# A change to a kernel

A Trainium2 kernel in raw Bass. Each change is traced through the code before it is run; then its result is given, and at the end why.

## The inputs

From the reference program:

~~~python
D_MODEL = 1024
BATCH = 1
SEQ = 1024
DEPTH = 1
DEC_BATCH = 8
DEC_SEQ = 8
PAST_LEN = 1024
PAGE_SIZE = 128
D_MIX = D_MODEL
HEAD_DIM = 64
H_GLA = (3 * D_MIX) // (8 * HEAD_DIM)
GLA_DK = HEAD_DIM // 2
GLA_DV = HEAD_DIM
GLA_LR = 16
GLA_GATE_NORM = 16.0
GLA_CHUNK = 64
GLA_W = H_GLA * GLA_DV
POOL_WIDTH = D_MIX // 4
POOL_WINDOWS = (2, 4, 8, 16)
POOL_GROUP = POOL_WIDTH // 4
POOL_HIST = 16 - 1
H_FOX = (3 * D_MIX) // (8 * HEAD_DIM)
FOX_W = H_FOX * HEAD_DIM
Q_BLOCK = 128
N_META = 16
EPS = 1e-6
SPLIT_SIZES = (H_GLA * GLA_DK, H_GLA * GLA_DK, GLA_W, GLA_LR, GLA_W,
               POOL_WIDTH, POOL_WIDTH,
               FOX_W, FOX_W, FOX_W, H_FOX, FOX_W)
D_IN = sum(SPLIT_SIZES)
SPLIT_IDX = tuple(sum(SPLIT_SIZES[:i + 1]) for i in range(len(SPLIT_SIZES) - 1))
kernel_name = "hymba_gla_pool_fox_step"
_drawn_inputs = setup_inputs
def setup_inputs(seed: int = 0) -> dict:
    key = jax.random.key(seed)
    ks = jax.random.split(key, 24)
    n_pages = PAST_LEN // PAGE_SIZE
    n_used = DEC_BATCH * n_pages
    n_phys = (n_used * 5) // 4
    nrm = jax.random.normal
    page_table = jax.random.permutation(ks[0], n_phys)[:n_used].reshape(DEC_BATCH, n_pages).astype(jnp.int32)
    fox_bias_base = jnp.linspace(1.0, 4.0, H_FOX)[None, :]
    return {
        "x_prompt": nrm(ks[1], (BATCH, SEQ, D_MODEL), jnp.float32),
        "x_sample": nrm(ks[2], (DEC_BATCH, DEC_SEQ, D_MODEL), jnp.float32),
        "cache_fox_k": nrm(ks[3], (DEPTH, n_phys, PAGE_SIZE, H_FOX, HEAD_DIM), jnp.float32),
        "cache_fox_v": nrm(ks[4], (DEPTH, n_phys, PAGE_SIZE, H_FOX, HEAD_DIM), jnp.float32),
        "cache_fox_logf": jax.nn.log_sigmoid(2.0 + 0.5 * nrm(ks[5], (DEPTH, n_phys, PAGE_SIZE, H_FOX), jnp.float32)),
        "state_gla": 0.5 * nrm(ks[6], (DEPTH, DEC_BATCH, H_GLA, GLA_DK, GLA_DV), jnp.float32),
        "state_pool": nrm(ks[7], (DEPTH, DEC_BATCH, POOL_HIST, POOL_WIDTH), jnp.float32),
        "page_table": page_table,
        "meta_tokens": nrm(ks[8], (N_META, D_MODEL), jnp.float32),
        "norm_pre": 1.0 + 0.05 * nrm(ks[9], (DEPTH, D_MODEL), jnp.float32),
        "norm_post": 1.0 + 0.05 * nrm(ks[10], (DEPTH, D_MODEL), jnp.float32),
        "w_in": nrm(ks[11], (DEPTH, D_MODEL, D_IN), jnp.float32) * D_MODEL ** -0.5,
        "gla_w_up": nrm(ks[12], (DEPTH, GLA_LR, H_GLA * GLA_DK), jnp.float32) * GLA_LR ** -0.5,
        "gla_b_gate": 0.1 * nrm(ks[13], (DEPTH, H_GLA * GLA_DK), jnp.float32),
        "gla_norm": 1.0 + 0.05 * nrm(ks[14], (DEPTH, GLA_DV), jnp.float32),
        "pool_w": nrm(ks[15], (DEPTH, 4, POOL_GROUP, POOL_GROUP), jnp.float32) * POOL_GROUP ** -0.5,
        "pool_scale": 1.0 + 0.1 * nrm(ks[16], (DEPTH, POOL_WIDTH), jnp.float32),
        "fox_b_f": fox_bias_base + 0.3 * nrm(ks[17], (DEPTH, H_FOX), jnp.float32),
        "w_out": nrm(ks[18], (DEPTH, D_MIX, D_MODEL), jnp.float32) * D_MIX ** -0.5,
    }
def setup_inputs(seed=0):
    import zlib
    import numpy as np
    out = dict(_drawn_inputs(seed))
    spreads = {}
    factors = {'cache_fox_logf': 3.956}
    for name, (base, spread) in spreads.items():
        noise = np.random.default_rng([zlib.crc32(name.encode()), seed]).standard_normal(out[name].shape)
        drawn = base * np.exp(spread * noise) if base else spread * noise
        out[name] = __import__('jax').numpy.asarray(drawn.astype(out[name].dtype))
    for name, factor in factors.items():
        out[name] = (out[name] * factor).astype(out[name].dtype)
    return out
~~~

## The kernel

This version passes the check below. Parts that the changes do not touch are left out, as marked.

~~~python
from contextlib import ExitStack
import concourse.bass as bass
from concourse import mybir
F32 = mybir.dt.float32
F32R = mybir.dt.float32r
BF16 = mybir.dt.bfloat16
I32 = mybir.dt.int32
ALU = mybir.AluOpType
ACT = mybir.ActivationFunctionType
AX = mybir.AxisListType
P = 128
D = 1024
KT = D // P
SEQ, NMETA = 1024, 16
NB, TS = 8, 8
LP = NMETA + SEQ
NS = NB * TS
NT = LP + NS
TH = NT // 3
NTILE = SEQ // P
H, HD = 6, 64
DK, DV = 32, 64
LR = 16
PAGE, NPAGE = 128, 8
PAST = PAGE * NPAGE
HIST = 15
CH = 64
NCH = SEQ // CH
EPS = 1e-6
GATE = 1.0 / 16.0
NEG = -1e30
SLOT = 384
W_GQ, W_GK, W_GV, W_LR, W_GG = 0, 192, 384, 768, 784
W_PV, W_PG, W_FQ, W_FK, W_FV, W_FF, W_FG = 1168, 1424, 1680, 2064, 2448, 2832, 2838
CHUNKS = [[(W_LR, 0, LR), (W_FF, 32, H)]]
# ... lines 36 to 44 left out
C_LF, C_GV, C_PV, C_GKA, C_GQA, C_QKB = 0, 1, 4, 6, 7, 8
C_FK, C_FQ, C_GG, C_PG, C_FG, C_FV = 9, 12, 15, 18, 20, 23
NCHUNK = len(CHUNKS)
GATES = list(range(C_GG, C_FG + 3))
GBLOCKS = [(NMETA + P * j, P) for j in range(NTILE)] + [(LP, NS), (0, NMETA)]
PIECES = [(NMETA, SLOT), (NMETA + SLOT, SLOT), (NMETA + 2 * SLOT, NT - NMETA - 2 * SLOT)]
# ... lines 51 to 71 left out
STEPS = {0: (2, 14), 4: (2, 24), 5: (14, 24), 6: (12, 24), 8: (6, 24), 13: (12, 24)}
SIDE = side_jobs()
def plan():
    units = [(j, p) for j in range(NTILE) for p in range(3)]
    steps = []
    for b in range(NB):
        keys = [("R", ("page_kT", b, g)) for g in range(NPAGE)]
        before = [("R", (k, b - 1)) for k in ("s_probsT_a", "s_probsT_b", "s_attend", "s_outT")] if b else []
        steps += keys[:3] + before[:1] + keys[3:5] + before[1:2] + keys[5:] + before[2:3] + [("S", ("seq", b))] + before[3:]
    tail = [("R", (k, NB - 1)) for k in ("s_probsT_a", "s_probsT_b", "s_attend", "s_outT")]
    last = 3 * SAMPLES_END
    weight = [j + 2 for j, _ in units[1:last]]
    order, given = [], 0
    def post(j, p):
        out = []
        for h in (2 * p, 2 * p + 1):
            out += [("R", ("probsT", j, h, i)) for i in range((j + 4) // 3)]
        return out + [("R", ("attend", j, p))]
    for n, (j, p) in enumerate(units):
        order += [("S", ("fox", j, 2 * p)), ("S", ("fox", j, 2 * p + 1))]
        mine = []
        if 1 <= n < last:
            upto = round(len(steps) * sum(weight[:n]) / sum(weight))
            mine, given = steps[given:upto], upto
        if n == last + 1:
            mine = tail
        behind = post(*units[n - 1]) if n else []
        order += behind[:-1] + mine + behind[-1:]
    order.append(("S", ("proj", NTILE)))
    order += post(*units[-1])
    return order + [("S", ("proj", t)) for t in range(NTILE)]
SAMPLES_END = 6
PLAN = plan()
RING = [k for c in range(NCHUNK) for k in SIDE[c]] + [k for t, k in PLAN if t == "R"]
RI = {k: i for i, k in enumerate(RING)}
SUSERS = [k for t, k in PLAN if t == "S"]
SF = {k: i for i, k in enumerate(SUSERS)}
PROJ = [k[1] for k in SUSERS if k[0] == "proj"]
def slot_of(user):
    if user[0] == "fox":
        return user[2] % 2
    return user[1] % 2 if user[0] == "seq" else PROJ.index(user[1]) % 2
SN = {k: sum(slot_of(x) == slot_of(k) for x in SUSERS[:SF[k]]) for k in SUSERS}
def drains_on_act(key):
    if key[0] == "page_kT":
        return key[2] % 2 == 1
    return key[0] == "probsT" and not (key[2] % 2 and key[3] == (key[1] + 4) // 3 - 1)
UNITS = [k for k in SUSERS if k[0] == "fox"]
UI = {k: i for i, k in enumerate(UNITS)}
def build(nc, a, o):
    with ExitStack() as ctx:
        def sb(name, shape, dt=F32):
            return ctx.enter_context(nc.sbuf_tensor(name, shape, dt))
        def sem(name):
            return ctx.enter_context(nc.semaphore(name))
        YF = sb("YF", [P, 14 * NT])
        Y = YF[:, 0:8 * NT].rearrange("p (s t) -> p s t", t=NT)
        QK = YF[:, 8 * NT:14 * NT].rearrange("p (s t) -> p s t", t=NT)
        xrows = YF[:, 0:9 * D].rearrange("p (t n) -> p t n", n=D)
        VR = sb("VR", [P, 10, 384])
        ident = sb("ident", [P, P])
        identb = sb("identb", [P, P], BF16)
# ... lines 134 to 137 left out
        pick_row = sb("pick_row", [P, H, P], BF16)
        mask_neg = sb("mask_neg", [P, P], BF16)
# ... lines 140 to 143 left out
        negF = sb("negF", [P, LP], BF16)
        small = sb("small", [P, 44])
# ... lines 146 to 148 left out
        pscale = small[:, 11:13]
        eps = small[:, 13:14]
        one = small[:, 14:15]
        ssq = small[:, 15:24]
        nmax = small[:, 24:30]
        rsum = small[:, 30:34]
        rinv = small[:, 34:38]
        zstat = small[:, 38:40]
        head_of = small[:, 40:44]
        bfox = sb("bfox", [H, 1])
        w_up = sb("w_up", [LR, H * DK])
        ebend = sb("ebend", [P, 2, 25])
        gstate = sb("gstate", [P, 3, 2, DV])
        logf_t = sb("logf_t", [P, 9, H])
        f_sum = sb("f_sum", [H, NS])
        f_last = sb("f_last", [H, NB])
        q_odd = sb("q_odd", [P, H * P])
        ptab = sb("ptab", [1, NB * NPAGE], I32)
        pidx = sb("pidx", [NB * NPAGE, 1], I32)
        PS = ctx.enter_context(nc.psum_tensor("PS", [P, 8, 512], F32))
        def stage(*tensors):
            with ExitStack() as s:
                return [s.enter_context(nc.sbuf_tensor(n, d, t)) for n, d, t in tensors]
# ... lines 172 to 175 left out
        _, pagesB, kT, sbias, sprob, q_diag, sprobT0, prob, probT = stage(
            ("RA2", [P, 6 * NT], F32), ("pagesB", [P, 2, NPAGE, 384], F32), ("kT", [P, 2, 3, PAST], F32),
            ("sbias", [96, 2, PAST + TS], F32), ("sprob", [96, 2, PAST + TS], F32),
            ("q_diag", [P, 3, NB, 32], F32), ("sprobT0", [P, NPAGE + 1, H * TS], F32),
            ("prob", [P, 3, LP], F32), ("probT", [P, 2, 9, P], F32))
        wol_a, _, yh0, yl0, wo_raw, xres, zout, woh, wol_b, gpost = stage(
            ("wol_a", [P, 6, D], F32R), ("pad_a", [P, 6 * NT - 6 * D], F32),
            ("yh0", [P, KT, P], F32R), ("yl0", [P, KT, P], F32R), ("wo_raw", [P, 2, D], F32),
            ("xres", [P, D], F32), ("zout", [P, D], F32),
            ("woh", [P, KT, D], F32R), ("wol_b", [P, 2, D], F32R), ("gpost", [P, D], F32))
        _, _, _, yh1, yl1 = stage(
            ("pad_b", [P, 6 * NT], F32), ("pad_c", [P, KT, P], F32), ("pad_d", [P, KT, P], F32),
            ("yh1", [P, KT, P], F32R), ("yl1", [P, KT, P], F32R))
        yh, yl = [yh0, yh1], [yl0, yl1]
        wol = [wol_a[:, k, :] for k in range(6)] + [wol_b[:, k, :] for k in range(2)]
        E = RA[:, :].rearrange("p (s t) -> p s t", t=NT)
# ... lines 192 to 200 left out
        HX = HIST + TS
# ... lines 202 to 216 left out
        at = 2 * NPAGE * 384
# ... lines 218 to 220 left out
        nf_d = nc.dram_tensor("minus_F", [NB, H, PAST + TS], F32, kind="Internal").ap()
# ... lines 222 to 233 left out
        wz = sem("wz")
        sq_done, rms_done, xs_done = sem("sq_done"), sem("rms_done"), sem("xs_done")
        xt_full, xg_done, xhi_done, xlo_done = sem("xt_full"), sem("xg_done"), sem("xhi_done"), sem("xlo_done")
        xlo_dve = sem("xlo_dve")
        whi_done, wlo_done = sem("whi_done"), sem("wlo_done")
        in_full = sem("in_full")
        in_free = [sem("in_free0"), sem("in_free1")]
        ring_full = sem("ring_full")
        ring_free = [sem("ring_free0"), sem("ring_free1")]
        s_full = sem("s_full")
        s_free = [sem("s_free0"), sem("s_free1")]
        act_step, dve_step = sem("act_step"), sem("dve_step")
        abs_done, ln_done, b_done, e_done, kd_sub, kd_exp = (
            sem("abs_done"), sem("ln_done"), sem("b_done"), sem("e_done"), sem("kd_sub"), sem("kd_exp"))
        zf_done, negF_done, page_scanned, fnew_done = sem("zf_done"), sem("negF_done"), sem("page_scanned"), sem("fnew_done")
        kb_moved = sem("kb_moved")
        qheads_done = sem("qheads_done")
        pool_done, kdseq_done, s0_scaled = sem("pool_done"), sem("kdseq_done"), sem("s0_scaled")
        osq_done, orstd_done, o_normed = sem("osq_done"), sem("orstd_done"), sem("o_normed")
        gexp_done, gated = sem("gexp_done"), sem("gated")
        sbias_zero, fprob_done, srows_zero = sem("sbias_zero"), sem("fprob_done"), sem("srows_zero")
        qdiag_zero, qdiag_done = sem("qdiag_zero"), sem("qdiag_done")
        smax_done, sexp_done, sprob_done = sem("smax_done"), sem("sexp_done"), sem("sprob_done")
        fmax_done = sem("fmax_done")
        wohi_done, wolo_done = sem("wohi_done"), sem("wolo_done")
        yhi_done, ylo_done = sem("yhi_done"), sem("ylo_done")
        zstat_done, z_done, y_done = sem("zstat_done"), sem("z_done"), sem("y_done")
        def bank(key):
            return PS[:, 6 + RI[key] % 2, :]
        def ring_take(pe, key):
            if RI[key] >= 2:
                pe.wait_ge(ring_free[RI[key] % 2], RI[key] // 2)
            return bank(key)
        def ring_ready(eng, key):
            eng.wait_ge(ring_full, RI[key] + 1)
            return bank(key)
        def freed(key):
            return ring_free[RI[key] % 2]
        def drained(eng, key):
            eng.wait_ge(ring_free[RI[key] % 2], RI[key] // 2 + 1)
        def chunk_psum(c):
            return PS[:, 3 * (c % 2):3 * (c % 2) + 3, 0:TH]
        def thirds(ap):
            return ap.rearrange("p (a t) -> p a t", t=TH)
        def chunk_stored(eng, c):
            eng.wait_ge(in_free[c % 2], c // 2 + 1)
        def s_slot(user):
            n = slot_of(user)
            return PS[:, 3 * n:3 * n + 3, :].rearrange("p b t -> p (b t)")
        def s_taken(pe, user):
            if SN[user]:
                pe.wait_ge(s_free[slot_of(user)], SN[user])
        def s_emptied(eng, user):
            eng.wait_ge(s_free[slot_of(user)], SN[user] + 1)
        def s_ready(eng, user):
            eng.wait_ge(s_full, SF[user] + 1)
        def head_rows(h):
            return slice(DK * (h % 4), DK * (h % 4) + DK)
        def group_rows(h):
            return slice(0, P) if h < 4 else slice(0, 64)
        def xcols(t):
            return [(0, P, NMETA + P * t)] if t < NTILE else [(0, NS, LP), (NS, NS + NMETA, 0)]
        def n_of(t):
            return P if t < NTILE else NS + NMETA
        def ycol(t):
            return NMETA + P * t if t < NTILE else LP
        def probsT_drain(eng, key, copy):
            _, j, h, i = key
            u = UI[("fox", j, h)]
            src = ring_ready(eng, key)
            lo, hi = 3 * i, min(3 * i + 3, j + 2)
            full = min(hi, j + 1) - lo
            if full:
                ins = copy(probT[:, u % 2, lo:lo + full, :], src[:, 0:P * full].rearrange("p (b q) -> p b q", q=P))
            if hi == j + 2:
                ins = copy(probT[0:NMETA, u % 2, j + 1, :], src[0:NMETA, P * full:P * full + P])
            ins.then_inc(freed(key), 1)
        def x_low(eng, i):
            eng.wait_ge(xhi_done, i + 1)
            for r0, r1, col in xcols(XORDER[i]):
                ins = eng.tensor_tensor(xl[:, :, col:col + r1 - r0], xg[:, i % 3, :, r0:r1],
                                        xh[:, :, col:col + r1 - r0].bitcast(F32), ALU.subtract)
            return ins
        XORDER = [NTILE] + list(range(NTILE))
        DVE_LOW = (4, 8)
        def x_low_done(eng, i):
            on_dve = sum(x <= i for x in DVE_LOW)
            eng.wait_ge(xlo_done, i + 1 - on_dve)
            if on_dve:
                eng.wait_ge(xlo_dve, on_dve)
        block = ctx.enter_context(nc.Block())
        wdst = wr[:, :, :, :]
        w_src = a["w_in"][0].rearrange("(k p) n -> p k n", p=P)
        W_COUNT = []
# ... lines 328 to 330 left out
        def _(sp):
            def load_x(t):
                if t < NTILE:
                    sp.dma_start(xrows[:, t, :], a["x_prompt"][0, P * t:P * t + P, :]).then_inc(d_x[t], 16)
                else:
                    sp.dma_start(xrows[0:NS, t, :], a["x_sample"].rearrange("b t n -> (b t) n")).then_inc(d_x[t], 16)
                    sp.dma_start(xrows[NS:NS + NMETA, t, :], a["meta_tokens"]).then_inc(d_x[t], 16)
            def load_w(c):
                if c == 0:
                    sp.wait_ge(wz, 1)
                if c >= 2:
                    sp.wait_ge(whi_done, c - 1)
                    sp.wait_ge(wlo_done, c - 1)
                for col, at_, n in CHUNKS[c]:
                    sp.dma_start(wr[:, c % 2, :, at_:at_ + n], w_src[:, :, col:col + n]).then_inc(d_w[c % 2], 16)
# ... lines 346 to 417 left out
            def store_rows(which, src, t, done):
                dp, ds = (o["fox_" + which + x].rearrange("z b t h d -> (z b t) (h d)") for x in "ps")
                if t < NTILE:
                    sp.dma_start(dp[P * t:P * t + P], src[:, t, :]).then_inc(done, 16)
                else:
                    sp.dma_start(dp[P * t:LP], src[0:NMETA, t, :]).then_inc(done, 16)
                    sp.dma_start(ds, src[NMETA:NMETA + NS, t, :]).then_inc(done, 16)
# ... lines 425 to 432 left out
            for b in range(NB):
                u = b % 2
                if b == 0:
                    sp.wait_ge(in_full, NCHUNK)
                elif b == 1:
                    outputs(NCHUNK - 1)
                    drained(sp, ("fv_rows", 7))
                else:
                    sp.wait_ge(ring_full, RI[("page_kT", b - 2, NPAGE - 1)] + 1)
                for g in range(NPAGE):
                    i = NPAGE * b + g
# ... lines 444 to 484 left out
            def link(ins):
                n[0] += 1
                ins.then_inc(pool_step, 1)
                g.wait_ge(pool_step, n[0])
            link(g.memset(wr[:, 0, :, :], 0.0))
            g.memset(eps[:, :], EPS).then_inc(wz, 1)
            def keep(ap, pattern, base, mult, fill=0.0, op=ALU.is_ge, last=False):
                ins = g.affine_select(out=ap, in_=ap, compare_op=op, fill=fill, base=base, pattern=pattern,
                                      channel_multiplier=mult)
                if last:
                    ins.then_inc(consts_set, 1)
                else:
                    link(ins)
# ... lines 498 to 503 left out
            def w_low(c):
                g.wait_ge(d_w[c % 2], W_COUNT[c])
                g.wait_ge(whi_done, c + 1)
                if c >= 2:
                    g.wait_ge(in_full, c - 1)
                g.tensor_tensor(wl[:, c % 2], wr[:, c % 2], wh[:, c % 2].bitcast(F32), ALU.subtract
                                ).then_inc(wlo_done, 1)
# ... lines 511 to 594 left out
        def _(act):
            n = [0]
            def link(ins):
                n[0] += 1
                ins.then_inc(act_step, 1)
                act.wait_ge(act_step, n[0])
            def x_squares(t):
                act.wait_ge(d_x[t], 16 if t < NTILE else 32)
                m = n_of(t)
                act.activation(squares[0:m, :], xrows[0:m, t, :], ACT.Square,
                               accum_out=ssq[0:m, t:t + 1]).then_inc(sq_done, 1)
                act.wait_ge(sq_done, XORDER.index(t) + 1)
                act.activation(refine[0:m, t:t + 1], ssq[0:m, t:t + 1], ACT.Identity, bias=eps[0:m, :], scale=1.0 / D)
                act.activation(rstd[0:m, t:t + 1], ssq[0:m, t:t + 1], ACT.Sqrt, bias=eps[0:m, :], scale=1.0 / D
                               ).then_inc(rms_done, 1)
            def x_high(i):
                t = XORDER[i]
                act.wait_ge(xg_done, i + 1)
                for r0, r1, col in xcols(t):
                    ins = act.activation(xh[:, :, col:col + r1 - r0], xg[:, i % 3, :, r0:r1], ACT.Copy)
                ins.then_inc(xhi_done, 1)
            def w_high(c):
                if c >= NCHUNK:
                    return
                act.wait_ge(d_w[c % 2], W_COUNT[c])
                if c >= 2:
                    act.wait_ge(in_full, c - 1)
                act.activation(wh[:, c % 2], wr[:, c % 2], ACT.Copy).then_inc(whi_done, 1)
# ... lines 623 to 632 left out
            def drain(key):
                kind = key[0]
                if kind == "gate":
# ... lines 636 to 640 left out
                    act.activation(E[0:r, g, TH * t:TH * t + TH], src[0:r, 0:TH], ACT.Identity,
                                   bias=bgate[0:r, g:g + 1]).then_inc(freed(key), 1)
                elif kind == "logf_rows":
                    src = ring_ready(act, key)
# ... lines 645 to 685 left out
                elif kind == "meansq":
                    _, i, q = key
                    col, m = PIECES[q]
                    src = ring_ready(act, key)
                    act.activation(E[:, 3 + i, col:col + m], src[:, 0:m], ACT.Ln, bias=eps[:, :]).then_inc(freed(key), 1)
                elif kind in ("k_rows", "fv_rows"):
                    t = key[1]
# ... lines 693 to 698 left out
            def store(c):
# ... lines 700 to 712 left out
                elif c == C_QKB:
                    act.wait_ge(in_full, c + 1)
                    act.activation(thirds(QK[0:64, 4, :]), src[64:P], ACT.Copy).then_inc(kb_moved, 1)
                elif C_FK <= c < C_FK + 3:
                    act.wait_ge(in_full, c + 1)
                    act.activation(thirds(QK[:, c - C_FK, :]), src, ACT.Copy).then_inc(done, 1)
                elif C_FQ <= c < C_FQ + 3:
                    act.wait_ge(in_full, c + 1)
                    if c == C_FQ + 2:
                        act.wait_ge(d_state_out, 32)
                    act.activation(thirds(QK[:, 3 + c - C_FQ, :]), src, ACT.Copy, scale=HD ** -0.5).then_inc(done, 1)
                elif c in GATES:
                    act.wait_ge(in_full, c + 1)
                    act.wait_ge(o_normed, 3)
                    if c >= C_GG + 2:
                        act.wait_ge(gated, GATES.index(c) - 1)
                    act.activation(thirds(gtmp[GATES.index(c) % 2]), src, ACT.Exp, scale=-1.0).then_inc(gexp_done, 1)
                elif C_FV <= c < C_FV + 3:
                    act.wait_ge(in_full, c + 1)
# ... lines 732 to 734 left out
            def extra(c):
# ... lines 736 to 745 left out
                if c == 1:
                    for (z, t), r in zip(gate_parts, (P, 64, H)):
                        act.activation(t, t, ACT.Ln, bias=one[0:r, :]).then_inc(ln_done, 1)
                if c == 2:
                    act.wait_ge(b_done, 1)
                    for g, r in ((0, P), (1, 64)):
                        act.activation(E[0:r, g, :], E[0:r, 4 + g, :], ACT.Exp, scale=GATE)
                        act.activation(E[0:r, 2 + g, :], E[0:r, 4 + g, :], ACT.Exp, scale=-GATE).then_inc(e_done, 1)
                if c == 3:
                    act.wait_ge(kd_sub, 1)
                    for g, r in ((0, P), (1, 64)):
                        act.activation(E[0:r, 4 + g, :], E[0:r, 4 + g, :], ACT.Exp, scale=GATE)
                        act.activation(ebend[0:r, g, :], ebend[0:r, g, :], ACT.Exp, scale=GATE).then_inc(kd_exp, 1)
                if c == 12:
                    drained(act, ("sample_out",))
# ... lines 761 to 775 left out
            def softmax_exp(user):
                if user[0] == "seq":
                    b = user[1]
                    act.wait_ge(smax_done, b + 1)
                    act.activation(sprob[:, b % 2, :], sprob[:, b % 2, :], ACT.Exp, bias=nmax[0:96, b % 2:b % 2 + 1],
                                   accum_out=rsum[0:96, b % 2:b % 2 + 1]).then_inc(sexp_done, 1)
                elif user[0] == "fox":
                    _, j, h = user
                    m = NMETA + P * (j + 1)
                    u = UI[user]
                    act.wait_ge(fmax_done, u + 1)
                    if u >= 3:
                        _, pj, ph = UNITS[u - 3]
                        act.wait_ge(ring_full, RI[("probsT", pj, ph, (pj + 4) // 3 - 1)] + 1)
                    act.activation(prob[:, u % 3, 0:m], s_slot(user)[:, 0:m], ACT.Exp,
                                   bias=nmax[:, 2 + u % 2:3 + u % 2],
                                   accum_out=rsum[:, 2 + u % 2:3 + u % 2]).then_inc(s_free[slot_of(user)], 1)
                else:
                    t = user[1]
                    n_ = PROJ.index(t)
                    m = P if t < NTILE else NS
                    s_ready(act, user)
                    if n_:
                        act.wait_ge(d_y, 16 * n_)
                    link(act.activation(zout[0:m, :], s_slot(user)[0:m, 0:D], ACT.Square, accum_out=zstat[0:m, 0:1]))
                    act.activation(small[0:m, 24:25], zstat[0:m, 0:1], ACT.Identity, bias=eps[0:m, :], scale=1.0 / D)
                    act.activation(zstat[0:m, 1:2], zstat[0:m, 0:1], ACT.Sqrt, bias=eps[0:m, :], scale=1.0 / D
                                   ).then_inc(zstat_done, 1)
            def wo_high(k):
                if k == 0:
                    drained(act, ("s_outT", NB - 1))
                act.wait_ge(d_wo[k % 2], 16 * (k // 2 + 1))
                act.activation(woh[:, k, :], wo_raw[:, k % 2, :], ACT.Copy).then_inc(wohi_done, 1)
# ... lines 809 to 849 left out
        def _(dve):
            n = [0]
            def link(ins):
                n[0] += 1
                ins.then_inc(dve_step, 1)
                dve.wait_ge(dve_step, n[0])
            def rsqrt(r, f):
                link(dve.reciprocal(r, r))
                link(dve.scalar_tensor_tensor(out=f, in0=f, scalar=r, in1=r, op0=ALU.mult, op1=ALU.mult))
                link(dve.tensor_scalar(f, f, -0.5, 1.5, ALU.mult, ALU.add))
            def x_scale(i):
                t = XORDER[i]
                m = n_of(t)
                dve.wait_ge(rms_done, i + 1)
                r, f = (x[0:m, t:t + 1] for x in (rstd, refine))
                rsqrt(r, f)
                dve.tensor_scalar(xrows[0:m, t, :], xrows[0:m, t, :], r, f, ALU.mult, ALU.mult
                                  ).then_inc(xs_done, 1)
            def x_pre(i):
                m = n_of(XORDER[i])
                u = 4 + 2 * (i % 2)
                dve.wait_ge(xt_full, i + 1)
                if i >= 3:
                    x_low_done(dve, i - 3)
                src = PS[:, u:u + 2, :].rearrange("p b (k t) -> p (b k) t", t=P)[:, :, 0:m]
                dve.tensor_tensor(xg[:, i % 3, :, 0:m], src, gpre[:, :, None].to_broadcast([P, KT, m]), ALU.mult
                                  ).then_inc(xg_done, 1)
# ... lines 877 to 884 left out
            def split_heads(j):
                c0, m = GBLOCKS[j]
                if j >= 2:
                    dve.wait_ge(ring_full, RI[("out", j - 2)] + 1)
                for g, r, n_ in ((0, P, 4), (1, 64, 2)):
                    ins = dve.tensor_tensor(q_heads[j % 2][0:r, 4 * g:4 * g + n_, 0:m],
                                            E[0:r, g, c0:c0 + m][:, None, :].to_broadcast([r, n_, m]),
                                            head_of[0:r, 0:n_, None].to_broadcast([r, n_, m]), ALU.mult)
                ins.then_inc(qheads_done, 1)
            def drain(key):
# ... lines 895 to 936 left out
                elif kind == "sample_state":
# ... lines 938 to 947 left out
                    dve.tensor_tensor(part, part, src[0:r, 0:4 * DV].rearrange("p (b v) -> p b v", v=DV),
                                      ALU.add).then_inc(freed(key), 1)
            def store(c):
                src = chunk_psum(c)
# ... lines 952 to 972 left out
                elif c in GATES:
                    g = gtmp[GATES.index(c) % 2]
                    dve.wait_ge(gexp_done, GATES.index(c) + 1)
                    if c < C_FG:
                        y = Y[:, c - C_GG, NMETA:NT]
# ... lines 978 to 992 left out
            def pool_windows(i):
# ... lines 994 to 997 left out
                if i == 1:
                    dve.wait_ge(ring_full, RI[("pool", 0, 2)] + 1)
                views = []
                for v, pa, pb_, lead, n_ in ((pv, psA, psB, 1, LP), (hx[i], hA, hB, 2, HX)):
                    cut = (lambda x, r, s0, s1, ld=lead: x[r, s0:s1] if ld == 1 else x[r, :, s0:s1])
                    views.append((v, pa, pb_, n_, cut))
                def add(dst, src, r, w):
                    for v, pa, pb_, n_, cut in views:
                        t = {"v": v, "a": pa, "b": pb_}
                        ins = dve.tensor_tensor(cut(t[dst], r, 2 * w - 1, n_), cut(t[src], r, 2 * w - 1, n_),
                                                cut(t[src], r, w - 1, n_ - w), ALU.add)
                    link(ins)
# ... lines 1010 to 1028 left out
            def extra(c):
                if c == 0:
                    chunk_stored(dve, C_LF)
                    dve.wait_ge(d_const, 16 * 7)
                    dve.tensor_scalar(logf, logf, bfox[:, 0:1], None, ALU.add).then_inc(zf_done, 1)
                    dve.wait_ge(abs_done, 3)
                    dve.wait_ge(zf_done, 1)
# ... lines 1036 to 1053 left out
                if c == 2:
# ... lines 1055 to 1062 left out
                    for h in range(H):
                        dve.tensor_tensor_scan(page_F[:, h, :], ones_row[:, 0:PAGE], page_lf[:, :, h], 0.0,
                                               ALU.mult, ALU.add).then_inc(page_scanned, 1)
                if c == 3:
                    dve.wait_ge(consts_set, 3)
# ... lines 1068 to 1073 left out
                    link(dve.tensor_tensor(r1, r1, f, ALU.subtract))
                    dve.tensor_copy(negF[64:64 + H, :], r1).then_inc(negF_done, 1)
                if c == C_QKB:
                    dve.wait_ge(in_free[0], C_QKB // 2 + 1)
                    for x in (gstate[64:P, :, 1, :], gstate_s[64:P, 1], q_heads[0][64:P, 4:H, :], q_heads[1][64:P, 4:H, :]):
                        dve.memset(x, 0.0)
                    dve.wait_ge(ring_full, RI[("pool", 1, 2)] + 1)
                    dve.memset(aT[:, :, :, :], 0.0)
                    split_heads(0)
# ... lines 1083 to 1099 left out
            for c in range(1, NCHUNK + 1):
# ... lines 1101 to 1103 left out
                extra(c - 1)
            dve.wait_ge(gated, len(GATES))
            dve.wait_ge(qdiag_zero, 1)
            for p_ in range(3):
# ... lines 1108 to 1113 left out
            def row_max(user):
                if user[0] == "seq":
# ... lines 1116 to 1121 left out
                    if b >= 2:
                        dve.wait_ge(ring_full, RI[("s_probsT_b", b - 2)] + 1)
                    dve.tensor_tensor_reduce(sprob[:, u, :], s_slot(user)[0:96, 0:PAST + TS], sbias[:, u, :], 1.0,
                                             -3e38, ALU.add, ALU.max, nmax[0:96, 4 + u:5 + u]
                                             ).then_inc(s_free[slot_of(user)], 1)
                    s_emptied(dve, user)
                    dve.tensor_scalar(nmax[0:96, u:u + 1], nmax[0:96, 4 + u:5 + u], -1.0, None, ALU.mult
                                      ).then_inc(smax_done, 1)
                elif user[0] == "fox":
                    u = UI[user]
                    s_ready(dve, user)
                    dve.tensor_reduce(nmax[:, 2 + u % 2:3 + u % 2], s_slot(user)[:, 0:NMETA + P * (user[1] + 1)],
                                      AX.X, ALU.max, negate=True).then_inc(fmax_done, 1)
            def finish(user):
                if user[0] == "seq":
                    b = user[1]
                    u = b % 2
                    dve.wait_ge(sexp_done, b + 1)
                    link(dve.reciprocal(rinv[0:96, u:u + 1], rsum[0:96, u:u + 1]))
                    dve.tensor_scalar(sprob[:, u, :], sprob[:, u, :], rinv[0:96, u:u + 1], None, ALU.mult
                                      ).then_inc(sprob_done, 1)
                elif user[0] == "fox":
                    u = UI[user]
                    m = NMETA + P * (user[1] + 1)
                    s_emptied(dve, user)
                    link(dve.reciprocal(rinv[:, 2 + u % 2:3 + u % 2], rsum[:, 2 + u % 2:3 + u % 2]))
                    dve.tensor_scalar(prob[:, u % 3, 0:m], prob[:, u % 3, 0:m], rinv[:, 2 + u % 2:3 + u % 2], None,
                                      ALU.mult).then_inc(fprob_done, 1)
                else:
                    t = user[1]
                    n_ = PROJ.index(t)
                    m = P if t < NTILE else NS
                    dve.wait_ge(zstat_done, n_ + 1)
                    if n_ == 0:
                        dve.wait_ge(d_post, 16)
                    rsqrt(zstat[0:m, 1:2], small[0:m, 24:25])
                    link(dve.tensor_scalar(zstat[0:m, 1:2], zstat[0:m, 1:2], small[0:m, 24:25], None, ALU.mult))
                    dve.scalar_tensor_tensor(out=zout[0:m, :], in0=s_slot(user)[0:m, 0:D], scalar=zstat[0:m, 1:2],
                                             in1=gpost[0:m, :], op0=ALU.mult, op1=ALU.mult
                                             ).then_inc(s_free[slot_of(user)], 1)
                    s_emptied(dve, user)
                    dve.wait_ge(d_xres, 16 * (n_ + 1))
                    dve.tensor_tensor(zout[0:m, :], zout[0:m, :], xres[0:m, :], ALU.add).then_inc(y_done, 1)
            pending = []
            for kind, key in PLAN:
# ... lines 1167 to 1217 left out
        def _(pe):
            pe.wait_ge(consts_set, 1)
            def product(out, parts, rhs_of):
                for k in range(KT):
                    sh, sl = parts(k)
                    mh, ml = rhs_of(k)
                    pe.matmul(out, sh, mh, start=(k == 0), stop=False)
                    pe.matmul(out, sh, ml, start=False, stop=False)
                    ins = pe.matmul(out, sl, mh, start=False, stop=(k == KT - 1))
                return ins
            def x_transposes(i):
                t = XORDER[i]
                u = 4 + 2 * (i % 2)
                m = n_of(t)
                pe.wait_ge(xs_done, i + 1)
                if i >= 2:
                    pe.wait_ge(xg_done, i - 1)
                for k in range(KT):
                    ins = pe.transpose(PS[:, u + k // 4, P * (k % 4):P * (k % 4) + m],
                                       xrows[0:m, t, P * k:P * k + P], ident[0:m, 0:m])
                ins.then_inc(xt_full, 1)
# ... lines 1239 to 1405 left out
            def page_kT(key):
                _, b, g = key
                out = ring_take(pe, key)
                if g == 0:
                    pe.wait_ge(d_k[b % 2], 16 * NPAGE * (b // 2 + 1))
                for i in range(3):
                    ins = pe.transpose(out[:, P * i:P * i + P], pages[b % 2][:, 0, g, P * i:P * i + P], ident[:, :])
                ins.then_inc(ring_full, 1)
            def sample_scores(user):
# ... lines 1415 to 1427 left out
                pe.matmul(out[0:96, PAST:PAST + TS], pick_q[:, :], mask_new[:, :], start=False, stop=True
                          ).then_inc(s_full, 1)
            def sample_probsT(key):
                b = key[1]
                u = b % 2
                out = ring_take(pe, key)
                pe.wait_ge(sprob_done, b + 1)
                g0 = 0 if key[0] == "s_probsT_a" else 4
                for g in range(4):
                    c0 = PAGE * (g0 + g)
                    ins = pe.transpose(out[:, 96 * g:96 * g + 96], sprob[:, u, c0:c0 + PAGE], ident[0:96, 0:96])
                if g0:
                    ins = pe.transpose(out[0:TS, 384:480], sprob[:, u, PAST:PAST + TS], ident[0:96, 0:96])
                ins.then_inc(ring_full, 1)
# ... lines 1442 to 1455 left out
            def sample_outT(key):
                drained(pe, ("s_attend", key[1]))
                out = ring_take(pe, key)
                pe.transpose(out[:, 0:96], s_rows, ident[0:96, 0:96]).then_inc(ring_full, 1)
            pe.wait_ge(negF_done, 1)
            chunk_stored(pe, NCHUNK - 1)
            chunk_stored(pe, NCHUNK - 2)
            def fox_scores(j, p_):
                m = NMETA + P * (j + 1)
                q0 = NMETA + P * j
                heads = [(h, s_slot(("fox", j, h)), slice(64 * (h % 2), 64 * (h % 2) + 64))
                         for h in (2 * p_, 2 * p_ + 1)]
                for h, _, _ in heads:
                    s_taken(pe, ("fox", j, h))
                for c0 in range(0, m, 512):
                    c1 = min(c0 + 512, m)
                    for h, out, rows in heads:
                        pe.matmul(out[:, c0:c1], QK[rows, 3 + p_, q0:q0 + P], QK[rows, p_, c0:c1],
                                  start=True, stop=False)
                for h, out, rows in heads:
                    for c0 in range(0, m, 512):
                        c1 = min(c0 + 512, m)
                        d0 = max(c0, q0)
                        ins = pe.matmul(out[:, c0:c1], pick_row[0:64 + H, h, :], negF[0:64 + H, c0:c1],
                                        start=False, stop=(d0 >= c1))
                        if d0 < c1:
                            ins = pe.matmul(out[:, d0:c1], identb[:, :], mask_neg[:, d0 - q0:c1 - q0],
                                            start=False, stop=True)
                    ins.then_inc(s_full, 1)
            def project_out(user):
                t = user[1]
                n_ = PROJ.index(t)
                m = P if t < NTILE else NS
                s_taken(pe, user)
                out = s_slot(user)
                pe.wait_ge(yhi_done, n_ + 1)
                pe.wait_ge(ylo_done, n_ + 1)
                pe.wait_ge(wolo_done, KT)
                for half in range(2):
                    cols = slice(512 * half, 512 * half + 512)
                    ins = product(out[0:m, cols], lambda k: (yh[n_ % 2][:, k, 0:m], yl[n_ % 2][:, k, 0:m]),
                                  lambda k: (woh[:, k, cols], wol[k][:, cols]))
                ins.then_inc(s_full, 1)
            fox_scores(0, 0)
            for key in SIDE[NCHUNK - 1]:
# ... lines 1501 to 1539 left out
INPUTS = ["x_prompt", "x_sample", "cache_fox_k", "cache_fox_v", "cache_fox_logf", "state_gla", "state_pool",
          "page_table", "meta_tokens", "norm_pre", "norm_post", "w_in", "gla_w_up", "gla_b_gate", "gla_norm",
          "pool_w", "pool_scale", "fox_b_f", "w_out"]
OUTPUTS = [("y_p", (1, SEQ, D)), ("y_s", (NB, TS, D)), ("fox_kp", (1, 1, LP, H, HD)), ("fox_vp", (1, 1, LP, H, HD)),
# ... lines 1544 to 1546 left out
def kernel(**inputs):
# ... lines 1548 to 1552 left out
    for name in INPUTS:
        x = np.ascontiguousarray(inputs[name])
        arrays[f"in_{name}_dram"] = x
        a[name] = nc.dram_tensor(f"in_{name}_dram", x.shape, mybir.dt.from_np(x.dtype), kind="ExternalInput").ap()
    for name, shape in OUTPUTS:
        o[name] = nc.dram_tensor(f"out_{name}_dram", shape, F32, kind="ExternalOutput").ap()
# ... lines 1559 to 1562 left out
~~~

## The check

Each version is built for the chip and then run in the instruction-level simulator with its race detector on. The run must end, and the outputs must be finite and agree with the reference within bounds. A version can fail by a data race, a semaphore race, a deadlock, NaN or inf, wrong values, a read of memory that it has not written, or a refusal by the build. The simulator fills memory that was never written with NaN and refuses most reads of bytes that still belong to an earlier tile.

## Change 1, to the kernel above

~~~diff
--- before.py
+++ after.py
@@ -96,7 +96,16 @@
         if n == last + 1:
             mine = tail
         behind = post(*units[n - 1]) if n else []
-        order += behind[:-1] + mine + behind[-1:]
+        tr, at = behind[:-1], behind[-1:]
+        if any(t == "S" for t, _ in mine):
+            i_s = [t for t, _ in mine].index("S")
+        else:
+            i_s = len(mine)
+        first, rest = mine[:i_s], mine[i_s:]
+        k = max(len(first), len(tr), 1)
+        for i in range(k):
+            order += tr[i * len(tr) // k:(i + 1) * len(tr) // k] + first[i * len(first) // k:(i + 1) * len(first) // k]
+        order += rest[:-1] + at + rest[-1:] if rest and rest[-1][0] != "S" else rest + at
     order.append(("S", ("proj", NTILE)))
     order += post(*units[-1])
     return order + [("S", ("proj", t)) for t in range(NTILE)]
@@ -104,13 +113,14 @@
 PLAN = plan()
 RING = [k for c in range(NCHUNK) for k in SIDE[c]] + [k for t, k in PLAN if t == "R"]
 RI = {k: i for i, k in enumerate(RING)}
+NSIDE = sum(len(SIDE[c]) for c in range(NCHUNK))
 SUSERS = [k for t, k in PLAN if t == "S"]
 SF = {k: i for i, k in enumerate(SUSERS)}
 PROJ = [k[1] for k in SUSERS if k[0] == "proj"]
 def slot_of(user):
     if user[0] == "fox":
         return user[2] % 2
-    return user[1] % 2 if user[0] == "seq" else PROJ.index(user[1]) % 2
+    return 0 if user[0] == "seq" else PROJ.index(user[1]) % 2
 SN = {k: sum(slot_of(x) == slot_of(k) for x in SUSERS[:SF[k]]) for k in SUSERS}
 def drains_on_act(key):
     if key[0] == "page_kT":
@@ -155,6 +165,7 @@
         rinv = small[:, 34:38]
         zstat = small[:, 38:40]
         head_of = small[:, 40:44]
+        tail_sum, tail_max = small[:, 40:42], small[:, 42:43]
         bfox = sb("bfox", [H, 1])
         w_up = sb("w_up", [LR, H * DK])
         ebend = sb("ebend", [P, 2, 25])
@@ -240,6 +251,7 @@
         in_free = [sem("in_free0"), sem("in_free1")]
         ring_full = sem("ring_full")
         ring_free = [sem("ring_free0"), sem("ring_free1")]
+        ring3_free = [sem(f"ring3_free{i}") for i in range(3)]
         s_full = sem("s_full")
         s_free = [sem("s_free0"), sem("s_free1")]
         act_step, dve_step = sem("act_step"), sem("dve_step")
@@ -258,19 +270,29 @@
         wohi_done, wolo_done = sem("wohi_done"), sem("wolo_done")
         yhi_done, ylo_done = sem("yhi_done"), sem("ylo_done")
         zstat_done, z_done, y_done = sem("zstat_done"), sem("z_done"), sem("y_done")
+        def place(key):
+            i = RI[key]
+            if i < NSIDE:
+                return 6 + i % 2, ring_free[i % 2], i // 2
+            i -= NSIDE
+            return 5 + i % 3, ring3_free[i % 3], i // 3
         def bank(key):
-            return PS[:, 6 + RI[key] % 2, :]
+            return PS[:, place(key)[0], :]
         def ring_take(pe, key):
-            if RI[key] >= 2:
-                pe.wait_ge(ring_free[RI[key] % 2], RI[key] // 2)
+            n, free, before = place(key)
+            if before:
+                pe.wait_ge(free, before)
+            elif RI[key] >= NSIDE and n >= 6:
+                pe.wait_ge(ring_free[n - 6], (NSIDE + 7 - n) // 2)
             return bank(key)
         def ring_ready(eng, key):
             eng.wait_ge(ring_full, RI[key] + 1)
             return bank(key)
         def freed(key):
-            return ring_free[RI[key] % 2]
+            return place(key)[1]
         def drained(eng, key):
-            eng.wait_ge(ring_free[RI[key] % 2], RI[key] // 2 + 1)
+            _, free, before = place(key)
+            eng.wait_ge(free, before + 1)
         def chunk_psum(c):
             return PS[:, 3 * (c % 2):3 * (c % 2) + 3, 0:TH]
         def thirds(ap):
@@ -280,6 +302,9 @@
         def s_slot(user):
             n = slot_of(user)
             return PS[:, 3 * n:3 * n + 3, :].rearrange("p b t -> p (b t)")
+        def s_tail(user):
+            n = user[1] * P + P + NMETA - 1024
+            return PS[:, 2, 0:n] if slot_of(user) == 0 else PS[:, 2, 16:16 + n]
         def s_taken(pe, user):
             if SN[user]:
                 pe.wait_ge(s_free[slot_of(user)], SN[user])
@@ -783,13 +808,17 @@
                     _, j, h = user
                     m = NMETA + P * (j + 1)
                     u = UI[user]
-                    act.wait_ge(fmax_done, u + 1)
+                    act.wait_ge(fmax_done, u + 1 if m <= 1024 or user[2] % 2 else u + 2)
                     if u >= 3:
                         _, pj, ph = UNITS[u - 3]
                         act.wait_ge(ring_full, RI[("probsT", pj, ph, (pj + 4) // 3 - 1)] + 1)
-                    act.activation(prob[:, u % 3, 0:m], s_slot(user)[:, 0:m], ACT.Exp,
-                                   bias=nmax[:, 2 + u % 2:3 + u % 2],
-                                   accum_out=rsum[:, 2 + u % 2:3 + u % 2]).then_inc(s_free[slot_of(user)], 1)
+                    top, total = nmax[:, 2 + u % 2:3 + u % 2], rsum[:, 2 + u % 2:3 + u % 2]
+                    if m > 1024:
+                        act.activation(prob[:, u % 3, 1024:m], s_tail(user), ACT.Exp, bias=top,
+                                       accum_out=tail_sum[:, u % 2:u % 2 + 1])
+                        m = 1024
+                    act.activation(prob[:, u % 3, 0:m], s_slot(user)[:, 0:m], ACT.Exp, bias=top,
+                                   accum_out=total).then_inc(s_free[slot_of(user)], 1)
                 else:
                     t = user[1]
                     n_ = PROJ.index(t)
@@ -1130,8 +1159,14 @@
                 elif user[0] == "fox":
                     u = UI[user]
                     s_ready(dve, user)
-                    dve.tensor_reduce(nmax[:, 2 + u % 2:3 + u % 2], s_slot(user)[:, 0:NMETA + P * (user[1] + 1)],
-                                      AX.X, ALU.max, negate=True).then_inc(fmax_done, 1)
+                    m = NMETA + P * (user[1] + 1)
+                    top = nmax[:, 2 + u % 2:3 + u % 2]
+                    if m <= 1024:
+                        dve.tensor_reduce(top, s_slot(user)[:, 0:m], AX.X, ALU.max, negate=True).then_inc(fmax_done, 1)
+                    else:
+                        dve.tensor_reduce(tail_max, s_tail(user), AX.X, ALU.max, negate=True)
+                        link(dve.tensor_reduce(top, s_slot(user)[:, 0:1024], AX.X, ALU.max, negate=True))
+                        dve.tensor_tensor(top, top, tail_max, ALU.min).then_inc(fmax_done, 1)
             def finish(user):
                 if user[0] == "seq":
                     b = user[1]
@@ -1144,7 +1179,10 @@
                     u = UI[user]
                     m = NMETA + P * (user[1] + 1)
                     s_emptied(dve, user)
-                    link(dve.reciprocal(rinv[:, 2 + u % 2:3 + u % 2], rsum[:, 2 + u % 2:3 + u % 2]))
+                    total = rsum[:, 2 + u % 2:3 + u % 2]
+                    if m > 1024:
+                        link(dve.tensor_tensor(total, total, tail_sum[:, u % 2:u % 2 + 1], ALU.add))
+                    link(dve.reciprocal(rinv[:, 2 + u % 2:3 + u % 2], total))
                     dve.tensor_scalar(prob[:, u % 3, 0:m], prob[:, u % 3, 0:m], rinv[:, 2 + u % 2:3 + u % 2], None,
                                       ALU.mult).then_inc(fprob_done, 1)
                 else:
@@ -1463,23 +1501,31 @@
             def fox_scores(j, p_):
                 m = NMETA + P * (j + 1)
                 q0 = NMETA + P * j
-                heads = [(h, s_slot(("fox", j, h)), slice(64 * (h % 2), 64 * (h % 2) + 64))
-                         for h in (2 * p_, 2 * p_ + 1)]
-                for h, _, _ in heads:
-                    s_taken(pe, ("fox", j, h))
-                for c0 in range(0, m, 512):
+                heads = [(h, ("fox", j, h), slice(64 * (h % 2), 64 * (h % 2) + 64)) for h in (2 * p_, 2 * p_ + 1)]
+                def piece(user, c0, c1):
+                    return s_tail(user) if c0 >= 1024 else s_slot(user)[:, c0:c1]
+                for _, user, _ in heads:
+                    s_taken(pe, user)
+                starts = list(range(0, m, 512))
+                starts = starts[2:] + starts[:2]
+                for c0 in starts:
                     c1 = min(c0 + 512, m)
-                    for h, out, rows in heads:
-                        pe.matmul(out[:, c0:c1], QK[rows, 3 + p_, q0:q0 + P], QK[rows, p_, c0:c1],
+                    for h, user, rows in heads:
+                        pe.matmul(piece(user, c0, c1), QK[rows, 3 + p_, q0:q0 + P], QK[rows, p_, c0:c1],
                                   start=True, stop=False)
-                for h, out, rows in heads:
-                    for c0 in range(0, m, 512):
+                        if c0 >= 1024:
+                            pe.matmul(piece(user, c0, c1), pick_row[0:64 + H, h, :], negF[0:64 + H, c0:c1],
+                                      start=False, stop=False)
+                            pe.matmul(piece(user, c0, c1), identb[:, :], mask_neg[:, c0 - q0:c1 - q0],
+                                      start=False, stop=True)
+                for h, user, rows in heads:
+                    for c0 in range(0, min(m, 1024), 512):
                         c1 = min(c0 + 512, m)
                         d0 = max(c0, q0)
-                        ins = pe.matmul(out[:, c0:c1], pick_row[0:64 + H, h, :], negF[0:64 + H, c0:c1],
+                        ins = pe.matmul(piece(user, c0, c1), pick_row[0:64 + H, h, :], negF[0:64 + H, c0:c1],
                                         start=False, stop=(d0 >= c1))
                         if d0 < c1:
-                            ins = pe.matmul(out[:, d0:c1], identb[:, :], mask_neg[:, d0 - q0:c1 - q0],
+                            ins = pe.matmul(s_slot(user)[:, d0:c1], identb[:, :], mask_neg[:, d0 - q0:c1 - q0],
                                             start=False, stop=True)
                     ins.then_inc(s_full, 1)
             def project_out(user):
~~~

### Trace

1. Hunks in order.
 - `plan()`: interleaves the transposes `tr` with leading sample keys `first`; `at` (attend) may now precede one last ring key.
 - `NSIDE`, `slot_of`: counts side keys; every `seq` takes score slot 0.
 - `small`: `tail_sum` (columns 40:42) and `tail_max` (42) alias `head_of` (40:44).
 - `ring3_free`, `place`, `ring_take`, `freed`, `drained`: after the side jobs the ring uses banks 5, 6, 7.
 - `s_tail`: fox columns from 1024 go to bank 2, columns 0:16 or 16:32.
 - `softmax_exp`, `row_max`, `finish`, `fox_scores`: split those columns off.

2. Plan. With `k = max(len(first), len(tr), 1)` the slices for i = 0..k-1 partition both lists in order. For 6 transposes and 4 keys, `tr` gives one per trip and `first` gives 0,1,1,0,1,1. With no S in `mine`, `first` is all of it and `rest` is empty, so `rest + at` adds only `at`. With `rest = [S, s_outT]` the result is S, attend, s_outT. The conditional covers the whole right side of `+=`. Every key appears once, and each list keeps its internal order. Every transpose still precedes the unit's seq, and seq precedes attend.

3. Does any slot-1 user still touch bank 5, now a ring bank? Fox width is 16+128(j+1): 144 at j=0, 912 at j=6, 1040 at j=7. Up to j=6 slot 1 ends inside bank 4. At j=7 the main part is 0:1024, banks 3 and 4. `proj` uses `0:D`, again two banks. `seq` needs 1032 columns, which would have reached bank 5 from slot 1; `return 0 if user[0] == "seq"` sends it to banks 0 to 2. Bank 5 is clear of score users.

4. Ring handover. The first plan key has i=0: bank 5, `before` 0, no wait. The earlier owner of bank 5 is an odd chunk's `chunk_psum`; PE ran `chunk_stored` for NCHUNK-1 and NCHUNK-2 ahead of `fox_scores(0, 0)`, so both halves have been read out. i=1 takes bank 6 and waits for `(NSIDE+1)//2`, the number of even side keys; i=2 takes bank 7 and waits for `NSIDE//2`, the odd ones. i=3 returns to bank 5 waiting for `ring3_free[0]` at 1; i=50 takes bank 7 waiting for 16, after i=2,5,...,47. Side keys keep their old banks and counts, including `drained(sp, ("fv_rows", 7))`.
 Can two increments on one `ring3_free` swap? The next key on a bank is written only after the previous drain's increment, so they are chained.

5. Does a three-deep ring weaken an implied order? `probT[:, u % 2]` is rewritten two users later; its drain waits for `ring_full` at `RI[key] + 1`, which counts PE outputs in order and so includes the earlier attend. That does not depend on depth. Before attend, however, `ring_take` used to imply that all keys up to RI-2 were drained, and now implies only RI-3. In a unit with no `mine`, RI-1 is the last probsT of the odd head (VectorE) and RI-2 is on ScalarE when the count is at least 2 (j >= 2). Whether attend waits for RI-2 by name is in left-out lines 1501 to 1539, so this stays open. The same holds for the waits in the left-out part of `sample_scores`.

6. Tail placement at j=7. `s_tail` has n = 896+128+16-1024 = 16, all within bank 2. Both heads share that bank; does the second head's `start=True` spoil the first head's sum? `starts` is [1024, 0, 512]. At 1024, head 0 issues its three matmuls with `stop=True` last, then head 1 starts. The Trainium skill's PSUM page says that `first_mm` clears bits over the bank, not data, and that TensorE matmuls complete in order. Head 0's group is finished, so its values survive. Bounds: `mask_neg` 112:128 and `negF` 1024:1040, exact fits. The main pass ends with d0 = 912, mask 0:112.

7. Bank collisions in bank 2. PE calls `s_taken` for both heads before writing. VectorE starts reading after head 0's `s_full`, whose matmul follows both tails, so no PE write remains there. VectorE then reads head 1's tail in the same bank; could ScalarE be reading head 0's tail? The even head waits for `fmax_done` at u+2, after both row maxima. For the last pair, u=46, that is 48, the total of users. The next PE write needs both `s_free`, each on the main Exp, which follows its tail Exp on ScalarE, a strict FIFO queue.

8. That wait could form a cycle: `finish(h0)` needs the even Exp, which needs `row_max(h1)`. If VectorE ran `finish(h0)` before `row_max(h1)`, it would stop. The two fox S entries are adjacent in PLAN and a `pending` list defers work, but the loop body is left out. PE issues both heads in one `fox_scores`, so `row_max(h1)` lacks no data. No cycle is visible.

9. `exp(n, h1)` waits for the last probsT of unit n-1's even head, three pieces at j >= 5, all drained by ScalarE. Two ring banks already required ScalarE to drain one before that Exp; three banks relax this. The ScalarE loop is also left out, so the effect of interleaved page keys cannot be completed by hand.

10. Reductions. `negate=True` gives -max for each part, and `ALU.min` of the two is the negated overall maximum. `tail_max` is written before the linked reduce, whose wait precedes the combine; VectorE is strict FIFO, so the earlier write is covered. `finish` adds `tail_sum` after `s_emptied`, with a link before the reciprocal. `tail_sum[u%2]` is reused under the same waits as `rsum`. All operands are SBUF columns or PSUM reads by allowed engines.

11. Alias with `head_of`: its printed reads are in `split_heads` on VectorE, in the chunk phase. `tail_max` is written later on VectorE, behind its wait for `gated` at `len(GATES)`, and ScalarE writes `tail_sum` only after late `fmax_done` values. No later printed reader exists.

12. Seq in slot 0: its columns 1024:1032 share bank 2 with j=7 tails. Samples end with unit 17 (j=5), j=7 starts at unit 21, and `s_free[0]` chains the users. Counts in `SN` are recomputed from `slot_of`.

13. Weighing: no printed line gives a certain fault. The riskiest new access is the two heads' tails sharing bank 2; `u + 1 if m <= 1024 or user[2] % 2 else u + 2` and the paired `s_taken` close it. The residual risks are a drain once implied by two-bank depth (a race) and the unseen loop orders (a deadlock). The forecast is a pass with moderate confidence.

Verdict before the run: it passes the check (chance of passing: 66 in 100).

### Result

The version failed with a data race.

~~~text
PsumBankConflict: PSUM bank conflict (core 0): PE WRITE(PS) and the earlier PE WRITE(PS) both use PSUM bank 2, partitions 0-31, and nothing orders them: the earlier instruction is PE instruction #3672 and engine PE is only synchronized with PE instructions through #3655. PSUM collision: two Tensor Engine matmuls from different row tiles (stationary operands at SBUF partitions 0 and 64, tiling mode 64x128) write the same PSUM bank quadrant (partitions 0-127 and 0-127) without ordering. The PE array runs different row tiles of one tiling mode concurrently; on trn2 this is NRT error 1004 (PSUM_COLLISION) at 4 or more fp32 columns per matmul and silently wrong sums at 1-2 columns.
Prior Instruction I-9008 :  PE Matmult wait:S[s_free1]>=21 out=[dt.float32@PS_set+1024:[[4096, 128], [1, 16]]] in=[dt.float32@YF_set+9856:[[15456, 64], [1, 16]], dt.float32@YF_set+13056:[[15456, 64], [1, 128]]] start_tensor_calc=True stop_tensor_calc=False tile_size=(64, 128) tile_position=(0, 0) 
Current Instruction I-9011 :  PE Matmult out=[dt.float32@PS_set+1040:[[4096, 128], [1, 16]]] in=[dt.float32@YF_set+999040:[[15456, 64], [1, 16]], dt.float32@YF_set+1002240:[[15456, 64], [1, 128]]] start_tensor_calc=True stop_tensor_calc=False tile_size=(64, 128) tile_position=(64, 0) 
~~~

## Trying a fix

Step 6 covered only the accumulation bits. The message reports two PE writes to PSUM bank 2: I-9008, at columns 1024:1040 with `tile_position=(0, 0)`, and I-9011, at 1040:1056 with (64, 0). These are the opening `QK` matmuls of heads 0 and 1 at j=7, since `s_free1`>=21 is `SN` after 7*3 odd users. `rows` puts them in different row tiles. The change's `s_tail` placed both in one bank; before it, each head had its own three banks. The PE array runs different row tiles concurrently, and PE is synchronized only through #3655, short of #3672, so queue order and disjoint columns do not help. A repair must make the odd tail wait for completion of the even one. Banks 0, 1, 3 and 4 hold the main parts and 5 to 7 the ring, so no free bank exists and a semaphore is the cure. The main passes keep heads in separate banks. Successive pairs are separated by the `s_free` waits.

~~~diff
--- before.py
+++ after.py
@@ -254,4 +254,5 @@
         ring3_free = [sem(f"ring3_free{i}") for i in range(3)]
         s_full = sem("s_full")
+        tail_done = sem("tail_done")
         s_free = [sem("s_free0"), sem("s_free1")]
         act_step, dve_step = sem("act_step"), sem("dve_step")
@@ -1512,4 +1513,6 @@
                     c1 = min(c0 + 512, m)
                     for h, user, rows in heads:
+                        if c0 >= 1024 and h % 2:
+                            pe.wait_ge(tail_done, p_ + 1)
                         pe.matmul(piece(user, c0, c1), QK[rows, 3 + p_, q0:q0 + P], QK[rows, p_, c0:c1],
                                   start=True, stop=False)
@@ -1517,6 +1520,8 @@
                             pe.matmul(piece(user, c0, c1), pick_row[0:64 + H, h, :], negF[0:64 + H, c0:c1],
                                       start=False, stop=False)
-                            pe.matmul(piece(user, c0, c1), identb[:, :], mask_neg[:, c0 - q0:c1 - q0],
-                                      start=False, stop=True)
+                            ins = pe.matmul(piece(user, c0, c1), identb[:, :], mask_neg[:, c0 - q0:c1 - q0],
+                                            start=False, stop=True)
+                            if h % 2 == 0:
+                                ins.then_inc(tail_done, 1)
                 for h, user, rows in heads:
                     for c0 in range(0, min(m, 1024), 512):
~~~

The even tail's last matmul raises `tail_done`, and matmuls complete in order, so the odd tail starts after all three even ones. Only j=7 has a tail, and its pairs run with p_ = 0, 1, 2, so the counts 1, 2, 3 match. The increment precedes its wait on PE, which rules out a cycle there. One semaphore is added. The remaining risk is a later fault at j=7, such as the even Exp's wait or a drain in unseen loops. Chance of passing: 80 in 100.

The patched version failed with a data race.

~~~text
RaceCondition: Single-core race (core 0)
WRITE(small) without proper synchronization with prior op READ(small) which is DVE instruction #569, but this WRITE is only synchronized with DVE instructions through #568.
Prior Instruction I-4376 : DVE TensorTensor wait:S[dve_step]>=118 out=[dt.float32@small_set+26:[[44, 128], [1, 1]]] in=[dt.float32@small_set+26:[[44, 128], [1, 1]], dt.float32@small_set+42:[[44, 128], [1, 1]]] op=AluOpType.min  update:S[fmax_done]++1
Current Instruction I-4378 : DVE TensorReduce wait:S[s_full]>=52 out=[dt.float32@small_set+42:[[44, 128], [1, 1]]] in=[dt.float32@PS_set+1040:[[4096, 128], [1, 16]]] op=AluOpType.max axis=AxisListType.X negate=True 
~~~

### A second try, on top of the first

The first fault is gone and another that it hid now shows: step 10 checked the link that guards the combine's read of `tail_max`, but not the next write. The prior operation I-4376, DVE #569, is user 42's `ALU.min`; it reads column 42 of `small` and raises `fmax_done`. The current I-4378, under `s_full`>=52, is user 43's first `tensor_reduce`, overwriting column 42. PE raises `s_full` without regard to that read, and the last link stops at #568. The change gave both heads one `tail_max`, while `top` alternates by `u % 2`. Before user u's tail reduce, VectorE must know that user u-1's combine is complete. `fmax_done` rises once per fox user, so waiting for u supplies this for every j=7 user, including across pairs. A second column would only move the problem two users on. `tail_sum` already alternates, and its rewrites follow the same waits as `rsum`.

~~~diff
--- before.py
+++ after.py
@@ -1166,4 +1166,5 @@
                         dve.tensor_reduce(top, s_slot(user)[:, 0:m], AX.X, ALU.max, negate=True).then_inc(fmax_done, 1)
                     else:
+                        dve.wait_ge(fmax_done, u)
                         dve.tensor_reduce(tail_max, s_tail(user), AX.X, ALU.max, negate=True)
                         link(dve.tensor_reduce(top, s_slot(user)[:, 0:1024], AX.X, ALU.max, negate=True))
~~~

At user u, VectorE has already issued exactly u increments of `fmax_done`, from user 43 on the last on the combine that reads `tail_max`; waiting for u then covers #569 and its successors. All those increments precede the wait on VectorE, so it adds no cycle or premature count. What remains is an unseen order at j=7: `finish` against the even Exp's wait, or a drain after attend that two-bank depth once implied. Chance of passing: 80 in 100.

The patched version passed the check.

The run confirms both waits together in the simulator; the patched version was not run on a chip. The `tail_done` wait cures the bank conflict and gives up any overlap of the two tails' row tiles. The second cause errs in "A second column would only move the problem two users on": the linked reduce of user u-1 already waits past user u-2's combine, so alternating columns would also be ordered. The first patch ran `tail_done` alone: that run no longer reported the bank conflict and stopped at the race on `tail_max`. The `fmax_done` wait was not run without `tail_done`. Its count of u rests on `row_max` taking the fox users in the order of `PLAN`, and the loop that calls it is among the left-out lines.

## Why change 1 failed

The Trainium skill's PSUM page gives the deciding rule: different row tiles may not access one bank at the same time, and software must order them. Before the change, these columns lay in banks 2 and 5, one bank for each head.

That page measures error 1004 for such writes at 4 or more columns. Here, however, two matmuls whose stationary operands start at partition 0 and cover 70 and 128 rows lie between the pair. Whether they keep it apart is not established, so chip harm is unclear.

The second fault is a write after a read. The check wants VectorE's read of `tail_max` complete, by a wait, before VectorE overwrites it; queue order alone does not satisfy it. The linked reduce precedes the combine that reads, so its wait cannot cover that read. Before the change, one `tensor_reduce` gave each head its maximum, and no shared scratch column existed. No harm on a chip is shown for this one.

The trace in hindsight. Step 6 went wrong. It saw that "both heads share that bank", but asked only whether `start=True` spoils the first sum, and took in-order completion as sufficient. The same PSUM page excepts different row tiles in one bank, and Part 3 of the Trainium skill's TensorE page shows row tiles running concurrently. The slice `slice(64 * (h % 2), 64 * (h % 2) + 64)`, set beside `s_tail`, shows the conflict.

Step 7 then checked bank 2 only between different engines. Step 13 named this very access and closed it with lines that order ScalarE, VectorE and later PE writes, not the two heads against each other.

Step 10 holds for the read after the write: the linked reduce's completion wait stands between the write of `tail_max` and its read. It did not ask the reverse question, what stands between that read and the next head's write. `tail_sum` has a column for each parity and `tail_max` has one for both, which was visible in the diff.

The deadlock that steps 8 and 9 left open did not occur in the patched version, nor did the race that step 5 left open.

To carry over. When a change moves outputs of matmuls of one tiling mode whose stationary operands start at different partitions into one PSUM bank quadrant, check the row tiles of each pair and look for a completion wait or an explicit drain between them; disjoint columns and issue order on the tensor queue do not satisfy the rule. For each new scratch column, check its next write against its last read as well as its read against its write.
